# A change to a kernel

A Trainium2 kernel in Tile. Each change is traced through the code before it is run; then its result is given, and at the end why.

## The inputs

From the reference program:

~~~python
D_MODEL = 1024
BATCH = 1
SEQ = 256
DEPTH = 2
HEAD_DIM = 64
GLA_HEADS = 4
GLA_DK = 64
GLA_DV = 128
GLA_GATE_RANK = 16
GLA_GATE_NORM = 16.0
GLA_CHUNK = 64
MOBA_HEADS = 4
MOBA_BLOCK = 256
MOBA_TOPK = 3
MOBA_Q_CHUNK = 16
DSA_HEADS = 4
DSA_TOPK = 256
IDX_HEADS = 8
IDX_DIM = 64
DSA_Q_CHUNK = 64
ROPE_THETA = 500000.0
ROPE_FRACTION = 4
MIX_WIDTH = GLA_HEADS * GLA_DV + MOBA_HEADS * HEAD_DIM + DSA_HEADS * HEAD_DIM
N_EXPERTS = 16
N_GROUPS = 4
EXPERTS_PER_GROUP = N_EXPERTS // N_GROUPS
TOP_K = 2
D_FF = 512
DN_ALPHA = (2 * DEPTH) ** 0.25
DN_BETA = (8 * DEPTH) ** -0.25
LN_EPS = 1e-5
RMS_EPS = 1e-6
IN_WIDTHS = (
    GLA_HEADS * GLA_DK, GLA_HEADS * GLA_DK, GLA_HEADS * GLA_DV, GLA_GATE_RANK, GLA_HEADS * GLA_DV,
    MOBA_HEADS * HEAD_DIM, MOBA_HEADS * HEAD_DIM, MOBA_HEADS * HEAD_DIM,
    DSA_HEADS * HEAD_DIM, DSA_HEADS * HEAD_DIM, DSA_HEADS * HEAD_DIM,
    IDX_HEADS * IDX_DIM, IDX_DIM, IDX_HEADS,
)
IN_WIDTH = sum(IN_WIDTHS)
def setup_inputs(seed: int = 0) -> dict:
    key = jax.random.key(seed)
    ks = jax.random.split(key, 16)
    f32 = jnp.float32
    def normal(k, shape, scale):
        return jax.random.normal(k, shape, f32) * scale
    x = normal(ks[0], (BATCH, SEQ, D_MODEL), 1.0)
    offsets = jax.random.randint(ks[1], (BATCH, 1), 0, 4096, dtype=jnp.int32)
    positions = offsets + jnp.arange(SEQ, dtype=jnp.int32)[None, :]
    w_in = normal(ks[2], (DEPTH, D_MODEL, IN_WIDTH), D_MODEL ** -0.5)
    gla_gate_up = normal(ks[3], (DEPTH, GLA_GATE_RANK, GLA_HEADS * GLA_DK), GLA_GATE_RANK ** -0.5)
    gla_gate_bias = normal(ks[4], (DEPTH, GLA_HEADS * GLA_DK), 0.1)
    gla_norm_gain = 1.0 + normal(ks[5], (DEPTH, GLA_DV), 0.01)
    w_out = normal(ks[6], (DEPTH, MIX_WIDTH, D_MODEL), MIX_WIDTH ** -0.5 * DN_BETA)
    ln_mix_g = 1.0 + normal(ks[7], (DEPTH, D_MODEL), 0.01)
    ln_mix_b = normal(ks[8], (DEPTH, D_MODEL), 0.01)
    router_w = normal(ks[9], (D_MODEL, N_EXPERTS), D_MODEL ** -0.5)
    router_bias = normal(ks[10], (N_EXPERTS,), 0.01)
    w_expert_gate = normal(ks[11], (DEPTH, N_EXPERTS, D_MODEL, D_FF), D_MODEL ** -0.5)
    w_expert_up = normal(ks[12], (DEPTH, N_EXPERTS, D_MODEL, D_FF), D_MODEL ** -0.5)
    w_expert_down = normal(ks[13], (DEPTH, N_EXPERTS, D_FF, D_MODEL), D_FF ** -0.5 * DN_BETA)
    ln_ffn_g = 1.0 + normal(ks[14], (DEPTH, D_MODEL), 0.01)
    ln_ffn_b = normal(ks[15], (DEPTH, D_MODEL), 0.01)
    return {'x': x, 'positions': positions, 'w_in': w_in, 'gla_gate_up': gla_gate_up,
            'gla_gate_bias': gla_gate_bias, 'gla_norm_gain': gla_norm_gain, 'w_out': w_out,
            'ln_mix_g': ln_mix_g, 'ln_mix_b': ln_mix_b, 'router_w': router_w,
            'router_bias': router_bias, 'w_expert_gate': w_expert_gate,
            'w_expert_up': w_expert_up, 'w_expert_down': w_expert_down,
            'ln_ffn_g': ln_ffn_g, 'ln_ffn_b': ln_ffn_b}
def setup_inputs(seed=0):
    import zlib
    import numpy as np
    out = dict(_drawn_inputs(seed))
    spreads = {}
    factors = {'gla_norm_gain': 16.294}
    for name, (base, spread) in spreads.items():
        noise = np.random.default_rng([zlib.crc32(name.encode()), seed]).standard_normal(out[name].shape)
        drawn = base * np.exp(spread * noise) if base else spread * noise
        out[name] = __import__('jax').numpy.asarray(drawn.astype(out[name].dtype))
    for name, factor in factors.items():
        out[name] = (out[name] * factor).astype(out[name].dtype)
    return out
~~~

## The kernel

This version passes the check below. Parts that the changes do not touch are left out, as marked.

~~~python
import math
from contextlib import ExitStack
import concourse.bass as bass
import concourse.tile as tile
from concourse import mybir
from concourse._compat import with_exitstack
F32 = mybir.dt.float32
F32R = mybir.dt.float32r
BF = mybir.dt.bfloat16
I32 = mybir.dt.int32
AF = mybir.ActivationFunctionType
OP = mybir.AluOpType
AX = mybir.AxisListType
P = 128
D = 1024
KT = D // P
L = 256
NT = L // P
DEPTH = 2
IN_W = 3672
E = 16
FF = 512
CAP = 64
ALPHA = (2 * DEPTH) ** 0.25
LN_EPS = 1e-5
RMS_EPS = 1e-6
BIG = 1e30
SENT = -3e38
THETA = 500000.0
TWO_PI = 2.0 * math.pi
CHUNKS = {"I": ([(3088, 584)], (3, 3, 2), (292, 292)), "GV": ([(512, 528)], (3, 3, 2), (264, 264)),
          "GK": ([(0, 512)], (4, 4), (512,)), "S": ([(2320, 512)], (4, 4), (512,)),
          "V": ([(2064, 256), (2832, 256)], (4, 4), (512,)), "M": ([(1552, 512)], (4, 4), (512,)),
          "GG": ([(1040, 512)], (4, 4), (512,))}
ORDER = ("I", "M", "V", "GV", "S", "GK", "GG")
OUT_ORDER = (6, 4, 0, 2)
NFEED = 15
EXTRA = ((0, "g", 2, "44", 2), (1, "d", 1, "22", 6), (2, "u", 2, "22", 6), (0, "g", 3, "42", 9), (0, "u", 1, "44", 9),
         (0, "d", 3, "22", 9), (1, "u", 1, "22", 9))
N_T1 = 6
N_T2 = 18
N_T4 = 8
N_SM = 12
N_WS = 3
N_FIRST = 4
N_AHEAD = 4
LAG = 2000.0
TRIG = 8000.0
N_FILL = 2
N_LAST = 2
N_WARM = 8
N_WARM2 = 3
P_OVER = 6
N_P0 = 512
class Order:
    HOP = 100.0
    FAR = 170.0
    NEAR = {"PE": 0.0, "ACT": 0.0, "DVE": 125.0, "POOL": 100.0}
    SETS = {AF.Exp: 0, AF.Ln: 1, AF.Sigmoid: 2, AF.Silu: 3, AF.Sin: 4}
    def __init__(self, nc):
        self.nc = nc
        self.clk = {"PE": 0.0, "ACT": 0.0, "DVE": 0.0, "POOL": 0.0}
        self.ready = {}
        self.banks = [0.0] * 8
        self.held = {}
        self.tasks = []
        self.table = None
        self.pe = _Lane(self, nc.tensor, "PE")
        self.act = _Lane(self, nc.scalar, "ACT")
        self.dve = _Lane(self, nc.vector, "DVE")
        self.pool = _Lane(self, nc.gpsimd, "POOL")
    def when(self, aps):
        return max([self.ready[a.tensor.name][0] for a in aps if a.tensor.name in self.ready], default=0.0) + self.HOP
# ... lines 74 to 86 left out
    def mark(self, name, lane):
        self.ready[name] = (self.clk[lane], lane)
    def take(self, name):
        self.banks.remove(min(self.banks))
        self.held[name] = 0.0
    def free(self, *aps):
        for a in aps:
            self.banks.append(self.held.pop(a.tensor.name))
    def due(self, want):
        if want is None:
            return 0.0
        if isinstance(want, int):
            free = sorted(self.banks)
            return free[want - 1] + self.HOP if len(free) >= want else None
        if isinstance(want, float):
# ... lines 102 to 111 left out
    def spawn(self, gen):
        t = [gen, None]
        if self._step(t):
            self.tasks.append(t)
    def _step(self, t):
        try:
            t[1] = next(t[0])
            return True
        except StopIteration:
            return False
    def poll(self):
        moved = True
        while moved:
            moved = False
            for t in list(self.tasks):
                d = self.due(t[1])
                if d is not None and d <= self.clk["PE"]:
                    if not self._step(t):
                        self.tasks.remove(t)
                    moved = True
                    break
# ... lines 133 to 149 left out
    def __init__(self, order, eng, lane):
        self.o, self.e, self.lane = order, eng, lane
    def cost(self, name, out, ins, kw, scalars=0):
        def free(a):
            n = 1
            for s in a.shape[1:]:
                n *= s
            return n
# ... lines 158 to 196 left out
def trunk_kernel(ctx, tc, x, positions, w_in, gate_up, gate_bias, norm_gain, w_out, ln_mix_g, ln_mix_b,
                 router_w, router_bias, w_eg, w_eu, w_ed, ln_ffn_g, ln_ffn_b, out, manual=True, dbg=None):
    nc = tc.nc
    cp = ctx.enter_context(tc.tile_pool(name="cp", bufs=1))
    fp = ctx.enter_context(tc.tile_pool(name="fp", bufs=NFEED))
    wp = ctx.enter_context(tc.tile_pool(name="wp", bufs=1))
    pp = ctx.enter_context(tc.tile_pool(name="pp", bufs=8, space=bass.MemoryType.PSUM))
    ctx.enter_context(tc.manual_schedule())
    od = Order(nc)
    pe, act, dve, pool = od.pe, od.act, od.dve, od.pool
    def dram(a, off, *dims):
        return bass.AP(tensor=a.tensor, offset=a.offset + off, ap=[list(d) for d in dims])
    def bank(name="ps"):
        b = pp.tile([P, 512], F32, name=name, tag="ps")
        od.take(b.tensor.name)
        return b
    def t2(name, shape=(P, 512), dt=F32):
        return wp.tile(list(shape), dt, name=name, tag="t2", bufs=N_T2)
    def t4(name, shape, dt=F32):
        return wp.tile(list(shape), dt, name=name, tag="t4", bufs=N_T4)
    def t1(name, shape, dt=F32):
        return wp.tile(list(shape), dt, name=name, tag="t1", bufs=N_T1)
    def sm(name, n, dt=F32, parts=P):
        return wp.tile([parts, n], dt, name=name, tag="sm", bufs=N_SM)
    def hT4(name, dt):
        return t4(name, (P, 4, L), dt)
    specs = []
    def w_cols(arr, layer, rows, width, r0, nk, cols):
        o = 0
        res = []
        for c, n in cols:
            res.append(((slice(0, nk), slice(o, o + n)), dram(arr, layer * rows * width + r0 * P * width + c,
                                                              [width, P], [P * width, nk], [1, n])))
            o += n
        return res, nk, o
    def w_pair(arr, l, p, rows, width, r0, nk):
        res = []
        for i in range(2):
            res.append(((slice(i * nk, i * nk + nk), slice(0, width)),
                        dram(arr, (l * E + 2 * p + i) * rows * width + r0 * P * width,
                             [width, P], [P * width, nk], [1, width])))
        return res, 2 * nk, width
    for l in range(DEPTH):
        for key in ORDER:
            cols, groups, _ = CHUNKS[key]
            k0 = 0
            for i, nk in enumerate(groups):
                specs.append(((l, key, i), w_cols(w_in, l, D, IN_W, k0, nk, cols)))
                k0 += nk
        for k0 in OUT_ORDER:
            specs.append(((l, "O", k0), w_cols(w_out, l, D, D, k0, 2, [(0, D)])))
        for p in range(E // 2):
            for nm, arr in (("g", w_eg), ("u", w_eu)):
                for i in range(4):
                    specs.append(((l, nm, p, i), w_pair(arr, l, p, D, FF, 2 * i, 2)))
            for k in range(4):
                u = w_pair(w_ed, l, p, FF, D, k, 1)
                if (p, k) == (E // 2 - 1, 3):
                    u = [((slice(0, 2), slice(512 * n, 512 * n + 512)),
                          dram(w_ed, ((l * E + 2 * p) * FF + k * P) * D + 512 * n, [D, P], [FF * D, 2], [1, 512]))
                         for n in range(2)], 2, D
                specs.append(((l, "d", p, k), u))
    feed = {}
    issued = [0]
    extra = {(l, nm, p, i) for l in range(DEPTH) for p, nm, i, _, _ in EXTRA}
    known = dict(specs)
    def more_extra(l, step):
        for p, nm, i, where, when in EXTRA:
            if when == step:
                parts, nk, w = known[l, nm, p, i]
                ts = []
                for (_, src), tag in zip(parts, where):
                    if tag == "4":
                        t = t4("wx", (P, D))
                        nc.sync.dma_start(t.rearrange("p (a n) -> p a n", n=w), src)
                        ts += [t[:, 0:512], t[:, 512:1024]]
                    else:
                        for j in range(2):
                            ts.append(t2("wx"))
                            nc.sync.dma_start(ts[-1], src[:, j] if nk == 4 else src[:, 0, 512 * j:512 * j + 512])
                feed[l, nm, p, i] = ts
    def more(n=1):
        for _ in range(n):
            while issued[0] < len(specs) and specs[issued[0]][0] in extra:
                issued[0] += 1
            if issued[0] >= len(specs):
                return
            key, (parts, nk, w) = specs[issued[0]]
            issued[0] += 1
            t = fp.tile([P, nk, w], F32, name="wf", tag="wf")
            for (ks, cs), src in parts:
                nc.sync.dma_start(t[:, ks, cs], src)
            feed[key] = t
    def tap(name, ap):
        if dbg is not None and name in dbg:
            nc.sync.dma_start(dbg[name], ap)
    h = []
    for t in range(NT):
        z = t4("h", (P, D))
        for n in range(2):
            nc.sync.dma_start(z[:, 512 * n:512 * n + 512], dram(x, t * P * D + 512 * n, [D, P], [1, 512]))
        h.append(z)
        more(1)
        od.ready[z.tensor.name] = (3500.0 + 3900.0 * t, "SP")
        od.ready[feed[specs[t][0]].tensor.name] = (5900.0 + 3900.0 * t, "SP")
    def lnvec(arr, l, name):
        g = t4(name, (P, D))
        nc.gpsimd.dma_start(g[0:1], dram(arr, l * D, [D, 1], [1, D]))
        nc.gpsimd.partition_broadcast(g, g[0:1])
        return g
    posi = cp.tile([P, NT], I32, name="posi")
    nc.scalar.dma_start(posi, dram(positions, 0, [1, P], [P, NT]))
    lnr = t1("lnr", (6 * KT + DEPTH, P))
    rw = cp.tile([P, KT, E], F32, name="rw")
    rb = cp.tile([P, E], F32, name="rb")
    gup = cp.tile([17, 256], F32, name="gup")
    def gate_weights(l):
        nc.sync.dma_start(gup[0:16], dram(gate_up, l * 16 * 256, [256, 16], [1, 256]))
        nc.sync.dma_start(gup[16:17], dram(gate_bias, l * 256, [256, 1], [1, 256]))
    more(N_FIRST)
    for i, (arr, l) in enumerate(((ln_mix_g, 0), (ln_mix_b, 0), (ln_mix_g, 1), (ln_mix_b, 1),
                                  (ln_ffn_g, 0), (ln_ffn_b, 0))):
        nc.sync.dma_start(lnr[i * KT:(i + 1) * KT], dram(arr, l * D, [P, KT], [1, P]))
    nc.sync.dma_start(lnr[6 * KT:6 * KT + DEPTH], dram(norm_gain, 0, [P, DEPTH], [1, P]))
    nc.sync.dma_start(rw, dram(router_w, 0, [E, P], [P * E, KT], [1, E]))
    nc.sync.dma_start(rb, dram(router_bias, 0, [0, P], [1, E]))
    gate_weights(0)
    more(NFEED - 2 - N_FIRST)
    ones = cp.tile([P, P], F32, name="ones")
    nc.gpsimd.memset(ones, 1.0)
    ident = cp.tile([P, P], F32, name="ident")
    nc.gpsimd.affine_select(out=ident, in_=ones, pattern=[[-1, P]], compare_op=OP.is_equal, fill=0.0,
                            base=0, channel_multiplier=1)
    madd = cp.tile([P, L], F32, name="madd")
    nc.gpsimd.memset(madd, 0.0)
    nc.gpsimd.affine_select(out=madd[:, P:], in_=madd[:, P:], pattern=[[-1, P]], compare_op=OP.is_ge,
                            fill=-BIG, base=0, channel_multiplier=1)
    triu = cp.tile([P, P], F32, name="triu")
    nc.gpsimd.affine_select(out=triu, in_=ones, pattern=[[1, P]], compare_op=OP.is_ge, fill=0.0,
                            base=0, channel_multiplier=-1)
    nc.gpsimd.memset(triu[0:64, 64:128], 0.0)
    trium = cp.tile([P, P], I32, name="trium")
    nc.gpsimd.tensor_copy(trium, triu)
    strict = cp.tile([P, P], BF, name="strict")
    strf = t1("strf", (P, P))
    nc.gpsimd.affine_select(out=strf, in_=ones, pattern=[[1, P]], compare_op=OP.is_gt, fill=0.0,
                            base=0, channel_multiplier=-1)
    nc.gpsimd.tensor_copy(strict, strf)
    ones_b = cp.tile([P, P], BF, name="ones_b")
    nc.gpsimd.tensor_copy(ones_b, ones)
    iota = cp.tile([P, CAP], F32, name="iota")
    nc.gpsimd.iota(iota, pattern=[[1, CAP]], base=0, channel_multiplier=0, allow_small_or_imprecise_dtypes=True)
    pref = cp.tile([P, E], F32, name="pref")
    nc.gpsimd.iota(pref, pattern=[[-1, E]], base=E, channel_multiplier=0, allow_small_or_imprecise_dtypes=True)
    below = cp.tile([P, 4, 4], I32, name="below")
    bel = sm("bel", 16)
    nc.gpsimd.affine_select(out=bel.rearrange("p (a j) -> p a j", j=4), in_=ones[:, 0:16].rearrange("p (a j) -> p a j", j=4),
                            pattern=[[1, 4], [-1, 4]], compare_op=OP.is_gt, fill=0.0, base=0, channel_multiplier=0)
    nc.gpsimd.tensor_copy(below.rearrange("p a j -> p (a j)"), bel)
    mhalf = cp.tile([P, 8], F32, name="mhalf")
    nc.gpsimd.memset(mhalf, -0.5)
    rc = cp.tile([P, NT, 16], F32, name="rc")
    rs = cp.tile([P, NT, 2, 8], F32, name="rs")
    def trig_tables():
        def free():
            return od.clk["DVE"] <= od.clk["PE"] + 300
# ... lines 363 to 370 left out
        yield free
        turns = sm("turns", 16)
        dve.tensor_scalar(turns, ang[:, 0:16], 1.0 / TWO_PI, None, op0=OP.mult)
        turni = sm("turni", 16, I32)
        dve.tensor_copy(turni, turns)
        dve.tensor_copy(turns, turni)
        yield free
# ... lines 378 to 385 left out
        def wrapped(a, n):
            dve.tensor_scalar(wrap[:, 0:n], a, math.pi, -TWO_PI, op0=OP.is_gt, op1=OP.mult)
            dve.tensor_add(a, a, wrap[:, 0:n])
# ... lines 389 to 405 left out
    def mm(o, a, b, start=True, stop=True):
        pe.matmul(o, a, b, start=start, stop=stop, skip_group_check=True)
    def tr(o, i):
        pe.transpose(o, i, ident[:i.shape[0], :i.shape[0]])
    cols = cp.tile([P, 6 * KT + DEPTH], F32, name="cols")
    lnT = cols[:, 0:6 * KT].rearrange("p (l g k) -> p l g k", l=3, g=2)
    rwc = cp.tile([P, KT, 2 * E], F32, name="rwc")
    nc.gpsimd.memset(rwc, 0.0)
    fold = cp.tile([P, E], F32, name="fold")
# ... lines 415 to 419 left out
    rbe = cp.tile([P, E], F32, name="rbe")
# ... lines 421 to 434 left out
        b_ = bank("rw")
# ... lines 436 to 444 left out
    def rope(y, off, nh, t):
        v = y[:, off:off + nh * 64].rearrange("p (h d) -> p h d", d=64)
        sw = bass.AP(tensor=y.tensor, offset=y.offset + off + 8, ap=[y.ap[0], [64, nh], [-8, 2], [1, 8]])
        ra = wp.tile([P, 128], F32, name="ra", tag="rp", bufs=2)[:, 0:nh * 16].rearrange("p (h j) -> p h j", h=nh)
        rb_ = wp.tile([P, 128], F32, name="rb", tag="rp", bufs=2)[:, 0:nh * 16].rearrange("p (h j) -> p h j", h=nh)
        dve.tensor_mul(ra, v[:, :, 0:16], rc[:, t, None, :].to_broadcast([P, nh, 16]))
        dve.tensor_mul(rb_.rearrange("p h (a j) -> p h a j", a=2), sw,
                       rs[:, t, None, :, :].to_broadcast([P, nh, 2, 8]))
        dve.tensor_add(v[:, :, 0:16], ra, rb_)
    def warm(n):
        b_ = bank("warm")
        for i in range(n):
            mm(b_[:, 0:L], ident, madd)
        od.free(b_)
    def split(ps, hi, lo, eng=dve, scale=None):
        if scale is not None:
            act.activation(hi, ps, AF.Copy, scale=scale)
            eng.scalar_tensor_tensor(lo, ps, scale, hi.bitcast(F32), op0=OP.mult, op1=OP.subtract)
            return
        act.activation(hi, ps, AF.Copy)
        eng.tensor_sub(lo, ps, hi.bitcast(F32))
    class Pieces:
        def __init__(self, plan, ahead):
            self.plan, self.ahead, self.made, self.i, self.j = plan, ahead, {}, 0, 0
            self.left = {}
            for key, _, _, _ in plan:
                self.left[key] = self.left.get(key, 0) + 1
        def fill(self, eng=dve):
            while self.i < len(self.plan) and self.i < self.j + self.ahead:
# ... lines 474 to 485 left out
                self.i += 1
        def next(self):
            self.fill()
            r = self.made.pop(self.j)
            self.j += 1
            return r
    def ln_stats(mv, st):
        dve.bn_aggr(mv[:, 0:2], st)
        dve.tensor_scalar(mv[:, 2:3], mv[:, 1:2], LN_EPS, None, op0=OP.add)
        pool.tensor_tensor(mv[:, 3:4], mv[:, 2:3], mhalf[:, 0:1], op=OP.pow)
# ... lines 496 to 536 left out
        b_ = bank("pv")
# ... lines 538 to 553 left out
    def weight_pieces(l):
        plan = []
        for key in ORDER:
            _, groups, cols = CHUNKS[key]
            for i, nk in enumerate(groups):
                plan += [((l, key, i), kk, cols[0] * j, n) for kk in range(nk) for j, n in enumerate(cols)]
        for k0 in OUT_ORDER:
            plan += [((l, "O", k0), kk, 512 * n, 512) for kk in range(2) for n in range(2)]
        return Pieces(plan, N_WS)
    def halves(l):
        return [hT4("hhi", F32R) for _ in range(2)], [hT4("hlo", F32R) for _ in range(2)]
    def split_t(l, t, z, hhi, hlo, affine, halves=(0, 1)):
        for kk in halves:
# ... lines 567 to 601 left out
        def leave(t, c0, c1, q):
            q.dma_start(dram(out, t * P * D + c0, [D, P], [1, c1 - c0]), z[t][:, c0:c1])
# ... lines 604 to 624 left out
    for l in range(DEPTH):
        done = set()
        def project(widths, res, first):
            yield 2 * len(widths)
            ps = [[bank("pj") for _ in widths] for _ in range(NT)]
# ... lines 630 to 659 left out
        def indexer(ps):
# ... lines 661 to 663 left out
            for t in range(NT):
                yq = t2("yq")
                yk = wp.tile([P, P], F32, name="yk", tag="yk", bufs=2)
# ... lines 667 to 734 left out
        def decays(ps):
# ... lines 736 to 790 left out
            done.add("decays")
        def project_gk(res):
            yield 2
            bq, bk = bank("gq"), bank("gk")
# ... lines 795 to 807 left out
        def linear(bq, bk):
# ... lines 809 to 847 left out
            S = []
# ... lines 849 to 897 left out
            done.add("og")
        def qk(ps, res, key):
            qkT = t4("qkT", (P, 4, L))
            ys = []
# ... lines 902 to 921 left out
        def values(ps):
            for t in range(NT):
                v = t2("v")
                act.activation(v, ps[t][0], AF.Copy)
                od.free(ps[t][0])
                vt.append(v)
            done.add("v")
            yield vt
        mixS, mixM, mixG = [], [], []
        def attend(key, deps, res, v0, madds, mixed):
            yield lambda: all(d in done for d in deps)
            yield [res[0]] + list(madds) + vt
            yield from softmax_pv(done, res[0], vt, v0, madds, mixed)
# ... lines 935 to 959 left out
        def out_mm(t, n, ah, al, w, first, last):
            sl = slice(t * P, (t + 1) * P)
            mm(po[t][n], ah[:, sl], w[0], start=first, stop=False)
            mm(po[t][n], ah[:, sl], w[1], start=False, stop=False)
            mm(po[t][n], al[:, sl], w[0], start=False, stop=last)
# ... lines 965 to 1026 left out
        mvs, pls = [sm("mv", 5) for _ in range(NT)], []
        def close_mix(late):
            zT = [hT4("zT", F32) for _ in range(2)]
            sts = [sm("st", 12).rearrange("p (a b) -> p a b", a=2) for _ in range(NT)]
            lgs, lsb = {}, {}
            def add_in(t, n):
                zs = h[t][:, 512 * n:512 * n + 512]
                dve.scalar_tensor_tensor(zs, zs, ALPHA, po[t][n], op0=OP.mult, op1=OP.add)
                od.free(po[t][n])
            def stat(t, n):
                dve.bn_stats(sts[t][:, n], h[t][:, 512 * n:512 * n + 512])
            def turned(t, kk):
                b_ = bank("tr")
                b3 = b_.rearrange("p (a n) -> p a n", a=4)
                for k in range(4):
                    tr(b3[:, k], h[t][:, (4 * kk + k) * P:(4 * kk + k + 1) * P])
                act.activation(zT[kk][:, :, t * P:(t + 1) * P], b3, AF.Copy)
                od.free(b_)
            def logits(t, kk):
                if kk == 0:
                    lgs[t] = bank("lgT")
                for j in range(4):
                    mm(lgs[t][32 * j:32 * j + 32, 0:P], rwc[:, 4 * kk + j], zT[kk][:, j, t * P:(t + 1) * P],
                       start=kk == 0, stop=kk == 1)
                if kk == 1:
                    lsb[t] = t1("lsb", (P, P))
                    act.activation(lsb[t], lgs[t][:, 0:P], AF.Copy)
                    od.free(lgs[t])
            def summed(t):
                pls.append(bank("lg"))
                mm(pls[t][:, 0:E], lsb[t], fold)
            def late_mm(n):
                for n_, ah, al, w, last in late:
                    if n_ == n:
                        out_mm(1, n, ah, al, w, False, last)
# ... lines 1062 to 1086 left out
        for i in range(2):
            tap(f"mS{l}{i}", mixS[i].bitcast(F32))
            tap(f"mM{l}{i}", mixM[i].bitcast(F32))
            tap(f"mG{l}{i}", mixG[i].bitcast(F32))
        od.run()
        more_extra(l, 9)
        lg = sm("lg", 32)
        for t in range(NT):
            dve.scalar_tensor_tensor(lg[:, t * E:(t + 1) * E], pls[t][:, 0:E], mvs[t][:, 3:4], rbe,
                                     op0=OP.mult, op1=OP.add)
            od.free(pls[t])
        sc = sm("sc", 32)
        act.activation(sc, lg, AF.Sigmoid)
        for t in range(NT):
            act.activation(h[t], h[t], AF.Identity, scale=mvs[t][:, 3:4], bias=mvs[t][:, 4:5])
        z = []
        def residual():
            g1, b1 = lnvec(ln_mix_g, l, "g1"), lnvec(ln_mix_b, l, "b1")
            z.extend(t4("z", (P, D)) for _ in range(NT))
            for t in range(NT):
                pool.tensor_mul(z[t], h[t], g1)
                pool.tensor_add(z[t], z[t], b1)
                tap(f"hm{l}{t}", z[t])
        warm(N_WARM)
        sel = sm("sel", 32)
        sel3 = sel.rearrange("p (t e) -> p t e", t=NT)
        sel4 = sel.rearrange("p (g e) -> p g e", e=4)
        dve.tensor_add(sel3, sc.rearrange("p (t e) -> p t e", t=NT), rb[:, None, :].to_broadcast([P, NT, E]))
        sums = sm("sums", 48).rearrange("p (g n) -> p g n", n=6)
        dve.tensor_add(sums[:, :, 0:2], sel4[:, :, 0:2], sel4[:, :, 2:4])
        dve.tensor_add(sums[:, :, 2:4], sel4[:, :, 0::2], sel4[:, :, 1::2])
        rev = bass.AP(tensor=sel.tensor, offset=sel.offset + 3, ap=[sel.ap[0], [4, 8], [-1, 2]])
        dve.tensor_add(sums[:, :, 4:6], sel4[:, :, 0:2], rev)
        gt, ge = (t1(nm, (P, 8, 4, 4)) for nm in ("gt", "ge"))
        xa, xj = (sel4[:, :, :, None].to_broadcast([P, 8, 4, 4]), sel4[:, :, None, :].to_broadcast([P, 8, 4, 4]))
        gs = sm("gs", 8)
# ... lines 1123 to 1128 left out
        at = sm("at", 8)
# ... lines 1130 to 1148 left out
        dve.tensor_add(pos, pos, pc[:, 0:32])
        comb = sm("comb", 32)
        comb3 = comb.rearrange("p (t e) -> p t e", t=NT)
        def slots(p):
            G = t1("G", (P, NT, 2, CAP))
            for t in range(NT):
                ps_ = pos[:, t * E + 2 * p:t * E + 2 * p + 2][:, :, None].to_broadcast([P, 2, CAP])
                dve.tensor_tensor(G[:, t], iota[:, None, :].to_broadcast([P, 2, CAP]), ps_, op=OP.is_equal)
            return G
        def gather(p, G):
            xT = t4("xT", (P, KT, P))
            for kk in range(2):
                b_ = bank("xT")
                b3 = b_.rearrange("p (a n) -> p a n", a=4)
                for k in range(4):
                    for t in range(NT):
                        mm(b3[:, k], h[t][:, (4 * kk + k) * P:(4 * kk + k + 1) * P],
                           G[:, t].rearrange("p a b -> p (a b)"), start=t == 0, stop=t == NT - 1)
                for k in range(4):
                    g_, c_ = lnT[:, l, 0, 4 * kk + k:4 * kk + k + 1], lnT[:, l, 1, 4 * kk + k:4 * kk + k + 1]
                    if kk == 0:
                        act.activation(xT[:, 4 * kk + k], b3[:, k], AF.Identity, scale=g_, bias=c_)
                    else:
                        dve.tensor_scalar(xT[:, 4 * kk + k], b3[:, k], g_, c_, op0=OP.mult, op1=OP.add)
                od.free(b_)
            return xT
        def weights(p, G):
            Gw = t1("Gw", (P, NT, 2, CAP))
            for t in range(NT):
                cs_ = comb[:, t * E + 2 * p:t * E + 2 * p + 2][:, :, None].to_broadcast([P, 2, CAP])
                dve.tensor_mul(Gw[:, t], G[:, t], cs_)
            return Gw
        def by_slot(Gw):
            b_ = bank("sT")
            for t in range(NT):
                tr(b_[:, t * P:(t + 1) * P], Gw[:, t].rearrange("p a b -> p (a b)"))
            sT = t1("sT", (P, L), F32R)
            ws = sm("ws", 1)
            dve.tensor_scalar(sT, b_[:, 0:L], 0.0, None, op0=OP.is_gt)
            dve.tensor_reduce(ws, b_[:, 0:L], AX.X, OP.add)
            od.free(b_)
            return sT, ws
        def place(b_, t, n, yt, sT, parts=(0, 1), start=True):
            for i in parts:
                mm(b_, sT[:, t * P:(t + 1) * P], yt[n][i], start=start and i == 0, stop=i == 1)
        def scatter(p, yt, sT):
            for t in range(NT):
                for n in range(2):
                    b_ = bank("sc")
                    place(b_, t, n, yt, sT)
                    zs = z[t][:, 512 * n:512 * n + 512]
                    if p == 0:
                        dve.scalar_tensor_tensor(zs, zs, ALPHA, b_,
                                                 op0=OP.mult, op1=OP.add)
                    else:
                        dve.tensor_add(zs, zs, b_)
                    od.free(b_)
        def overflow():
            with tc.If(rmax > CAP):
                hTo = [hT4("hTo", F32) for _ in range(2)]
                for t in range(NT):
                    for kk in range(2):
                        b_ = bank("tr")
                        b3 = b_.rearrange("p (a n) -> p a n", a=4)
                        for k in range(4):
                            tr(b3[:, k], h[t][:, (4 * kk + k) * P:(4 * kk + k + 1) * P])
                        for k in range(4):
                            act.activation(hTo[kk][:, k, t * P:(t + 1) * P], b3[:, k], AF.Identity,
                                           scale=lnT[:, l, 0, 4 * kk + k:4 * kk + k + 1],
                                           bias=lnT[:, l, 1, 4 * kk + k:4 * kk + k + 1])
                        od.free(b_)
                for e in range(E):
                    gu = {}
                    for nm, arr in (("g", w_eg), ("u", w_eu)):
                        for t in range(NT):
                            gu[nm, t] = bank("gu")
                        for k in range(KT):
                            w = t2("wo")
                            nc.gpsimd.dma_start(w, dram(arr, ((l * E + e) * D + k * P) * FF, [FF, P], [1, FF]))
                            for t in range(NT):
                                mm(gu[nm, t], hTo[k // 4][:, k % 4, t * P:(t + 1) * P], w,
                                   start=k == 0, stop=k == KT - 1)
                    aTs = []
                    for t in range(NT):
                        av = t2("act")
                        act.activation(av, gu["g", t], AF.Silu)
                        dve.tensor_mul(av, av, gu["u", t])
                        od.free(gu["g", t], gu["u", t])
                        b_ = bank("aT")
                        b3 = b_.rearrange("p (a n) -> p a n", a=4)
                        for f in range(4):
                            tr(b3[:, f], av[:, f * P:(f + 1) * P])
                        aT = t2("actT", (P, 4, P))
                        act.activation(aT, b3, AF.Copy)
                        od.free(b_)
                        aTs.append(aT)
                    for n in range(2):
                        py = [bank("y") for _ in range(NT)]
                        for k in range(4):
                            w = t2("wo")
                            nc.gpsimd.dma_start(w, dram(w_ed, ((l * E + e) * FF + k * P) * D + 512 * n, [D, P], [1, 512]))
                            for t in range(NT):
                                mm(py[t], aTs[t][:, k], w, start=k == 0, stop=k == 3)
                        for t in range(NT):
                            zs = z[t][:, 512 * n:512 * n + 512]
                            dve.scalar_tensor_tensor(zs, py[t], over[:, t * E + e:t * E + e + 1], zs,
                                                     op0=OP.mult, op1=OP.add)
                        od.free(*py)
        G = slots(0)
        xT = gather(0, G)
        dve.tensor_mul(comb, hot, sc)
        den = sm("den", NT)
        dve.tensor_reduce(den, comb3, AX.X, OP.add)
        dve.reciprocal(den, den)
        dve.tensor_mul(comb3, comb3, den[:, :, None].to_broadcast([P, NT, E]))
        over = sm("over", 32)
        dve.scalar_tensor_tensor(over, pos, float(CAP), comb, op0=OP.is_ge, op1=OP.mult)
# ... lines 1266 to 1269 left out
        dve.tensor_copy(cnti, cnt)
        late = None
        rmax = None
        for p in range(E // 2):
            gu = []
            for nm in ("g", "u"):
                b_ = bank("gu")
                for i in range(4):
                    u = feed.pop((l, nm, p, i))
                    for k in (2 * i, 2 * i + 1):
                        for e in range(2):
                            mm(b_[64 * e:64 * e + 64], xT[:, k, 64 * e:64 * e + 64], u[2 * e + k % 2] if type(u) is list else u[:, 2 * e + k % 2],
                               start=k == 0, stop=k == KT - 1)
                    if type(u) is not list:
                        more()
                gu.append(b_)
                if nm == "g":
                    av = t2("act")
                    act.activation(av, b_, AF.Silu)
                    Gw = weights(p, G)
                    if p + 1 < E // 2:
                        G = slots(p + 1)
            if p == 0:
                residual()
            dve.tensor_mul(av, av, gu[1])
            od.free(*gu)
            sT, ws = by_slot(Gw)
            if p + 1 < E // 2 and p != P_OVER:
                xT = gather(p + 1, G)
            b_ = bank("aT")
            b3 = b_.rearrange("p (a n) -> p a n", a=4)
            for f in range(4):
                tr(b3[:, f], av[:, f * P:(f + 1) * P])
            aT = t2("actT", (P, 4, P))
            act.activation(aT, b3, AF.Copy)
            od.free(b_)
            if late:
                scatter(*late)
            if p == E // 2 - 1:
                sb = {}
                for n in range(2):
                    sb[0, n] = bank("sc")
                    mm(sb[0, n], ident, z[0][:, 512 * n:512 * n + 512], start=True, stop=False)
            py = [bank("y") for _ in range(2)]
            for k in range(4):
                u = feed.pop((l, "d", p, k))
                for n in range(2):
                    for e in range(2):
                        mm(py[n][64 * e:64 * e + 64], aT[:, k, 64 * e:64 * e + 64],
                           u[2 * e + n] if type(u) is list else u[:, e, 512 * n:512 * n + 512],
                           start=k == 0, stop=k == 3)
                if type(u) is not list:
                    more()
            yt = [[t2("yt", dt=F32R) for _ in range(2)] for _ in range(2)]
            for n in range(2):
                split(py[n], *yt[n], scale=ws)
            od.free(*py)
            late = p, yt, sT
            if p == P_OVER:
                xT = gather(p + 1, G)
                scatter(*late)
                late = None
                overflow()
                g2, b2 = lnvec(ln_ffn_g, l, "g2"), lnvec(ln_ffn_b, l, "b2")
                if l + 1 < DEPTH:
                    gate_weights(l + 1)
            if p == 0:
                rmax = nc.values_load(cnti[0:1, 0:1], min_val=0, max_val=L)
        last = l == DEPTH - 1
        if not last:
            pieces = weight_pieces(l + 1)
            hhi, hlo = halves(l + 1)
            pieces.ahead = N_FILL
            pieces.fill(pool)
        _, yt, sT = late
        for t, n, i in ((0, 0, 0), (1, 0, None), (0, 0, 1), (0, 1, 0), (1, 0, 0), (1, 0, 1), (0, 1, 1), (1, 1, None),
                        (1, 1, 0), (1, 1, 1)):
# ... lines 1347 to 1349 left out
            else:
                place(sb[t, n], t, n, yt, sT, (i,), False)
        if last:
            finish(z, sb, g2, b2)
            break
        warm(N_WARM2)
        def close(t, z, hhi, hlo, nxt=l + 1, sb=sb, g2=g2, b2=b2):
            st = sm("st", 12).rearrange("p (a b) -> p a b", a=2)
            mv = sm("mv", 5)
            for n in range(2):
                yield sb[t, n]
                yield "DVE", 100.0
                dve.bn_stats(st[:, n], sb[t, n])
            ln_stats(mv, st)
            yield mv
            if t == 0:
                for n in range(2):
                    c = slice(512 * n, 512 * n + 512)
                    dve.scalar_tensor_tensor(z[:, c], sb[t, n], mv[:, 0:1], g2[:, c], op0=OP.subtract, op1=OP.mult)
                    dve.scalar_tensor_tensor(z[:, c], z[:, c], mv[:, 3:4], b2[:, c], op0=OP.mult, op1=OP.add)
                    od.free(sb[t, n])
                    od.spawn(split_t(nxt, t, z, hhi, hlo, None, (n,)))
                    yield "DVE", 100.0
            else:
                dve.tensor_scalar(mv[:, 4:5], mv[:, 0:1], mv[:, 3:4], -1.0, op0=OP.mult, op1=OP.mult)
                for n in range(2):
                    act.activation(z[:, 512 * n:512 * n + 512], sb[t, n], AF.Identity, scale=mv[:, 3:4], bias=mv[:, 4:5])
                    od.free(sb[t, n])
                begun.add(("st", nxt))
                od.spawn(split_t(nxt, t, z, hhi, hlo, 2, (1,)))
                yield from split_t(nxt, t, z, hhi, hlo, 2, (0,))
                yield lambda: f"hT{nxt}{t}1" in od.ready
                pool.tensor_mul(z, z, g2)
                pool.tensor_add(z, z, b2)
        for t in range(NT):
            od.spawn(close(t, z[t], hhi, hlo))
        h = z
_INS = ['x', 'positions', 'w_in', 'gla_gate_up', 'gla_gate_bias', 'gla_norm_gain', 'w_out', 'ln_mix_g', 'ln_mix_b',
        'router_w', 'router_bias', 'w_expert_gate', 'w_expert_up', 'w_expert_down', 'ln_ffn_g', 'ln_ffn_b']
def kernel(**inputs):
    import numpy as _np
    import concourse.bacc as _bacc
    from concourse.bass_utils import run_bass_kernel_spmd as _run
    nc = _bacc.Bacc("TRN2", target_bir_lowering=False, num_devices=1)
    arrays, args = {}, []
    for name in _INS:
        a = _np.ascontiguousarray(inputs[name])
        arrays[f"in_{name}_dram"] = a
        args.append(nc.dram_tensor(f"in_{name}_dram", a.shape, mybir.dt.from_np(a.dtype), kind="ExternalInput").ap())
    args.append(nc.dram_tensor("out_0_dram", (1, L, D), F32, kind="ExternalOutput").ap())
# ... lines 1400 to 1404 left out
~~~

## The check

Each version is built for the chip and then run in the instruction-level simulator with its race detector on. The run must end, and the outputs must be finite and agree with the reference within bounds. A version can fail by a data race, a semaphore race, a deadlock, NaN or inf, wrong values, a read of memory that it has not written, or a refusal by the build. The simulator fills memory that was never written with NaN and refuses most reads of bytes that still belong to an earlier tile. Tile gives a tile its slot at its first write; tiles of one tag take their slots in the order in which the code first writes them, while other ready work may be reordered; a deadlock over slots is found when the kernel is built. The race detector takes semaphore waits and drains, with what follows from them, as order. Queue order serves between TensorE's matmuls and transposes, except in the row-tile case below; on another engine it does not order a compute instruction's write after an earlier compute instruction's read, whatever the distance. It also counts as data races, when nothing orders them, two engines on one PSUM bank and 32-partition quadrant, reads included; two matmuls from different row tiles of one tiling mode into one bank and quadrant; and two Pool instructions in which different Q7 cores both read or both write the same 16 partitions, the cores being counted from each operand's start partition. A wait on an engine's compute instruction covers its earlier compute instructions. Most reads of SBUF or PSUM bytes last written under another tensor's name are refused, padding included.

## Change 1, to the kernel above

~~~diff
--- before.py
+++ after.py
@@ -35,22 +35,27 @@
 ORDER = ("I", "M", "V", "GV", "S", "GK", "GG")
 OUT_ORDER = (6, 4, 0, 2)
 NFEED = 15
-EXTRA = ((0, "g", 2, "44", 2), (1, "d", 1, "22", 6), (2, "u", 2, "22", 6), (0, "g", 3, "42", 9), (0, "u", 1, "44", 9),
-         (0, "d", 3, "22", 9), (1, "u", 1, "22", 9))
-N_T1 = 6
-N_T2 = 18
+EXTRA = ((2, "u", 0, "44", 2), (2, "d", 1, "22", 6), (0, "d", 3, "22", 7), (1, "d", 2, "22", 7), (1, "g", 3, "44", 9),
+         (0, "g", 2, "42", 9), (1, "u", 0, "22", 9))
+N_T1 = 4
+N_T2 = 20
 N_T4 = 8
 N_SM = 12
-N_WS = 3
+N_WS = 5
 N_FIRST = 4
-N_AHEAD = 4
+N_AHEAD = 6
 LAG = 2000.0
 TRIG = 8000.0
-N_FILL = 2
+N_FILL = 1
 N_LAST = 2
 N_WARM = 8
 N_WARM2 = 3
 P_OVER = 6
+OVER_AT = 1
+LANES = "AAAA", "AADD"
+V_AT = "u"
+P_VEC1 = 4, 1
+P_VEC2 = 5, 2
 N_P0 = 512
 class Order:
     HOP = 100.0
@@ -299,11 +304,12 @@
         more(1)
         od.ready[z.tensor.name] = (3500.0 + 3900.0 * t, "SP")
         od.ready[feed[specs[t][0]].tensor.name] = (5900.0 + 3900.0 * t, "SP")
-    def lnvec(arr, l, name):
-        g = t4(name, (P, D))
-        nc.gpsimd.dma_start(g[0:1], dram(arr, l * D, [D, 1], [1, D]))
-        nc.gpsimd.partition_broadcast(g, g[0:1])
-        return g
+    def lnvecs(arrs, l):
+        t = fp.tile([P, 2, D], F32, name="vec", tag="wf")
+        for i, arr in enumerate(arrs):
+            nc.gpsimd.dma_start(t[0:1, i], dram(arr, l * D, [D, 1], [1, D]))
+            nc.gpsimd.partition_broadcast(t[:, i], t[0:1, i])
+        return t[:, 0], t[:, 1]
     posi = cp.tile([P, NT], I32, name="posi")
     nc.scalar.dma_start(posi, dram(positions, 0, [1, P], [P, NT]))
     lnr = t1("lnr", (6 * KT + DEPTH, P))
@@ -1100,13 +1106,12 @@
         for t in range(NT):
             act.activation(h[t], h[t], AF.Identity, scale=mvs[t][:, 3:4], bias=mvs[t][:, 4:5])
         z = []
-        def residual():
-            g1, b1 = lnvec(ln_mix_g, l, "g1"), lnvec(ln_mix_b, l, "b1")
-            z.extend(t4("z", (P, D)) for _ in range(NT))
-            for t in range(NT):
-                pool.tensor_mul(z[t], h[t], g1)
-                pool.tensor_add(z[t], z[t], b1)
-                tap(f"hm{l}{t}", z[t])
+        def residual(t, n):
+            c = slice(512 * n, 512 * n + 512)
+            r = t2("res")
+            dve.scalar_tensor_tensor(r, h[t][:, c], ALPHA, g1[:, c], op0=OP.mult, op1=OP.mult)
+            dve.scalar_tensor_tensor(r, b1[:, c], ALPHA, r, op0=OP.mult, op1=OP.add)
+            dve.tensor_add(z[t][:, c], z[t][:, c], r)
         warm(N_WARM)
         sel = sm("sel", 32)
         sel3 = sel.rearrange("p (t e) -> p t e", t=NT)
@@ -1155,7 +1160,7 @@
                 ps_ = pos[:, t * E + 2 * p:t * E + 2 * p + 2][:, :, None].to_broadcast([P, 2, CAP])
                 dve.tensor_tensor(G[:, t], iota[:, None, :].to_broadcast([P, 2, CAP]), ps_, op=OP.is_equal)
             return G
-        def gather(p, G):
+        def gather(p, G, between=None, lanes=None):
             xT = t4("xT", (P, KT, P))
             for kk in range(2):
                 b_ = bank("xT")
@@ -1166,11 +1171,13 @@
                            G[:, t].rearrange("p a b -> p (a b)"), start=t == 0, stop=t == NT - 1)
                 for k in range(4):
                     g_, c_ = lnT[:, l, 0, 4 * kk + k:4 * kk + k + 1], lnT[:, l, 1, 4 * kk + k:4 * kk + k + 1]
-                    if kk == 0:
+                    if (lanes or ("AAAA", "DDDD"))[kk][k] == "A":
                         act.activation(xT[:, 4 * kk + k], b3[:, k], AF.Identity, scale=g_, bias=c_)
                     else:
                         dve.tensor_scalar(xT[:, 4 * kk + k], b3[:, k], g_, c_, op0=OP.mult, op1=OP.add)
                 od.free(b_)
+                if kk == 0 and between:
+                    between()
             return xT
         def weights(p, G):
             Gw = t1("Gw", (P, NT, 2, CAP))
@@ -1191,15 +1198,16 @@
         def place(b_, t, n, yt, sT, parts=(0, 1), start=True):
             for i in parts:
                 mm(b_, sT[:, t * P:(t + 1) * P], yt[n][i], start=start and i == 0, stop=i == 1)
-        def scatter(p, yt, sT):
-            for t in range(NT):
+        def scatter(p, yt, sT, tiles=range(NT)):
+            if p == 0:
+                z.extend(t4("z", (P, D)) for _ in range(NT))
+            for t in tiles:
                 for n in range(2):
                     b_ = bank("sc")
                     place(b_, t, n, yt, sT)
                     zs = z[t][:, 512 * n:512 * n + 512]
                     if p == 0:
-                        dve.scalar_tensor_tensor(zs, zs, ALPHA, b_,
-                                                 op0=OP.mult, op1=OP.add)
+                        act.activation(zs, b_, AF.Copy)
                     else:
                         dve.tensor_add(zs, zs, b_)
                     od.free(b_)
@@ -1282,6 +1290,10 @@
                                start=k == 0, stop=k == KT - 1)
                     if type(u) is not list:
                         more()
+                    if (p, nm, i) == (P_OVER + 1, "g", OVER_AT):
+                        overflow()
+                    if p == P_OVER and nm == V_AT:
+                        residual(i // 2, i % 2)
                 gu.append(b_)
                 if nm == "g":
                     av = t2("act")
@@ -1289,27 +1301,37 @@
                     Gw = weights(p, G)
                     if p + 1 < E // 2:
                         G = slots(p + 1)
-            if p == 0:
-                residual()
             dve.tensor_mul(av, av, gu[1])
             od.free(*gu)
             sT, ws = by_slot(Gw)
-            if p + 1 < E // 2 and p != P_OVER:
-                xT = gather(p + 1, G)
-            b_ = bank("aT")
-            b3 = b_.rearrange("p (a n) -> p a n", a=4)
-            for f in range(4):
-                tr(b3[:, f], av[:, f * P:(f + 1) * P])
-            aT = t2("actT", (P, 4, P))
-            act.activation(aT, b3, AF.Copy)
-            od.free(b_)
-            if late:
-                scatter(*late)
+            def turn():
+                b_ = bank("aT")
+                b3 = b_.rearrange("p (a n) -> p a n", a=4)
+                for f in range(4):
+                    tr(b3[:, f], av[:, f * P:(f + 1) * P])
+                aT = t2("actT", (P, 4, P))
+                act.activation(aT, b3, AF.Copy)
+                od.free(b_)
+                made.append(aT)
+            made = []
             if p == E // 2 - 1:
                 sb = {}
                 for n in range(2):
                     sb[0, n] = bank("sc")
                     mm(sb[0, n], ident, z[0][:, 512 * n:512 * n + 512], start=True, stop=False)
+                    if n == 0:
+                        turn()
+            elif p == P_OVER:
+                scatter(*late, (0,))
+                turn()
+                scatter(*late, (1,))
+            elif late:
+                xT = gather(p + 1, G)
+                turn()
+                scatter(*late)
+            else:
+                xT = gather(p + 1, G, turn)
+            aT, = made
             py = [bank("y") for _ in range(2)]
             for k in range(4):
                 u = feed.pop((l, "d", p, k))
@@ -1319,18 +1341,21 @@
                            u[2 * e + n] if type(u) is list else u[:, e, 512 * n:512 * n + 512],
                            start=k == 0, stop=k == 3)
                 if type(u) is not list:
-                    more()
+                    if (p, k) == P_VEC1:
+                        g1, b1 = lnvecs((ln_mix_g, ln_mix_b), l)
+                    elif (p, k) == P_VEC2:
+                        g2, b2 = lnvecs((ln_ffn_g, ln_ffn_b), l)
+                    else:
+                        more()
             yt = [[t2("yt", dt=F32R) for _ in range(2)] for _ in range(2)]
             for n in range(2):
                 split(py[n], *yt[n], scale=ws)
             od.free(*py)
             late = p, yt, sT
             if p == P_OVER:
-                xT = gather(p + 1, G)
-                scatter(*late)
+                xT = gather(p + 1, G, lambda: scatter(p, yt, sT), LANES)
                 late = None
-                overflow()
-                g2, b2 = lnvec(ln_ffn_g, l, "g2"), lnvec(ln_ffn_b, l, "b2")
+                more()
                 if l + 1 < DEPTH:
                     gate_weights(l + 1)
             if p == 0:
@@ -1383,6 +1408,7 @@
                 pool.tensor_add(z, z, b2)
         for t in range(NT):
             od.spawn(close(t, z[t], hhi, hlo))
+        more()
         h = z
 _INS = ['x', 'positions', 'w_in', 'gla_gate_up', 'gla_gate_bias', 'gla_norm_gain', 'w_out', 'ln_mix_g', 'ln_mix_b',
         'router_w', 'router_bias', 'w_expert_gate', 'w_expert_up', 'w_expert_down', 'ln_ffn_g', 'ln_ffn_b']
~~~

### Trace

1. Hunks in order.
- Constants: new `EXTRA` set; `N_T1` 6→4, `N_T2` 18→20, `N_WS` 5, `N_AHEAD` 6, `N_FILL` 1; new `OVER_AT`, `LANES`, `V_AT`, `P_VEC1`, `P_VEC2`.
- `lnvecs`: one `[P, 2, D]` tile of tag "wf" replaces two "t4" tiles.
- `residual(t, n)`: VectorE, new "t2" tile `r`, adds into `z`.
- `gather`: engine per `k` from `lanes`; a `between` hook after `kk == 0`.
- `scatter`: `z` is allocated at `p == 0` and written by a ScalarE copy; `tiles` argument.
- Expert loop: `overflow()` moves to p=7, "g", i=1; `residual` runs at p=6, "u".
- `turn()` wraps the `aT` transposes; new order per p.
- Down loop: `lnvecs` replaces `more()` at (4,1) and (5,2).
- p=6 tail: `gather` with `LANES` and `scatter` between; an added `more()`; another at layer end.

2. Space. "t1" tiles are at most 1 KiB per partition (`G`: 2·2·64·4 = 1024 bytes), so two fewer slots free 2 KiB. Two more "t2" slots cost 4 KiB. `vec` is 8192 bytes, equal to the "O" feed tile `[P, 2, 1024]`. Growth is about 2 KiB, plus whatever `N_WS` sizes; `fill` is left out, so the total cannot be formed.

3. Arithmetic of `z`. Before: z = ALPHA·(h·g1+b1) + the placed sums. Now `scatter(0, …)`, issued at p=1, writes `zs` for t=0,1 and n=0,1 by `AF.Copy`, covering all of `z`. `residual(i // 2, i % 2)` for i=0..3 gives (0,0),(0,1),(1,0),(1,1), each adding ALPHA·h·g1 + ALPHA·b1. `g1` is bound at p=4, before p=6. Is every pair scattered once? Pairs 0..4 at p=1..5, pair 5 by the two calls at p=6, pair 6 by the lambda, pair 7 by the closing `place`. `late` is None at p=7 and the first branch takes it. `tiles=(0,)` occurs only with pair 5, so `z.extend` runs once. The sum is unchanged.

4. Readers of `z` and `h` at p=7. `overflow()` adds into `z` at "g", i=1, before `mm(sb[0, n], ident, z[0]…)`. `rmax` is loaded at p=0. Banks around it: the open "gu" bank plus at most four "gu" banks inside, then fewer; under 8. The open group's bank is its own tile, so the inner `start=True` matmuls clear other banks only.

5. "t1" with 4 slots; write order G0, Gw0, G1, sT0, Gw1, G2, sT1, Gw2, G3, sT2.
- At sT0: Gw0, G1, sT0 live; G0 is done after `weights`.
- At G2: sT0 (read by `scatter` later in p=1), G1 (last read by Gw1, just before), Gw1, G2: four.
- At sT1: sT0, Gw1, G2, sT1 live, G1 released: four exactly.
- At Gw2: sT1, G2, Gw2; sT0 was scattered in p=1. G3 makes four, sT2 reuses G2's slot.
- p=6: sT5, Gw6, G7, sT6: four. p=7: G7, Gw7, sT7.
The printed loop fits. `gt`, `ge` readers and other "t1" uses are left out.

6. "t4" with 8 slots. Step 9 extras take three ("44", "42"), step 2 takes two ("44"). With `h[0]`, `h[1]` and xT0 that is 8. At p=0 `gather(1, …)` needs a ninth tile: xT0 and the (0,"g",2) tile are finished by then. At p=1, xT2 and `z[0]`, `z[1]`: live are h×2, (2,"u",0)×2, xT2, z×2 = 7. This closes.

7. "wf" with 15 slots. Before, each pop was followed by one `more()`. Now (4,1) and (5,2) give the freed slot to `vec`. `g1` is last read at p=6 "u", and the `more()` at the p=6 tail follows it. `g2` is read in `close`, whose tasks are only spawned when the final `more()` is issued. That load needs `vec`'s slot or another. If slots are taken as freed, it waits for `close`, and its tile is the fifteenth ahead, needed late. `close` reads no feed tile in the printed lines. The `nc.sync` queue could hold behind it; `run` and `fill` are left out. A slot deadlock is possible, not shown.

8. `lnvecs` operands. The GpSimd DMA writes `t[0:1, i]`, 4096 bytes on partition 0; `partition_broadcast` fills `t[:, i]` from start partition 0, all SBUF. Both halves are written under `vec` before any read. `residual` takes two SBUF inputs from partition 0, same quadrant.

9. `LANES = "AAAA", "AADD"` at p=6. For kk=0 all four reads of `b3[:, k]` are on ScalarE. For kk=1: k=0,1 are `act.activation(xT[:, 4], b3[:, 0])`, `(xT[:, 5], b3[:, 1])`; k=2,3 are `dve.tensor_scalar(xT[:, 6], b3[:, 2])`, `(xT[:, 7], b3[:, 3])`. `b_` is `[P, 512]` fp32, one bank; `b3[:, k]` is columns 128k..128k+127 on all 128 partitions, so all four quadrants. This is the only place where two engines read one `xT` bank with no data link. The Trainium skill, PSUM — Partial Sum Buffer, states that a ScalarE read with a VectorE read of one bank and quadrant collides, disjoint columns included.

10. Does anything order them? Data: both sides wait on the matmuls; outputs are disjoint slices of `xT`; scalars come from `lnT`, written long before. VectorE's preceding instructions are the scatter adds of pair 6, which wait on TensorE `place` matmuls, which waited on `split`'s ScalarE copies, all earlier than the k=0,1 activations. So no data edge covers them. Tile, however, tracks bank overlap: any two-engine pair on the same bank within one tensor is serialised, reads included. Both reads here are within the one tile `b_`. That puts a wait of the k=2 VectorE read on the k=1 ScalarE read, and a wait on that instruction covers k=0. `tc.manual_schedule()` is entered; the kernel has no semaphore of its own, so Tile still generates the waits. The suspicion closes on that tracker.

11. Other bank pairs. `scatter` at p=0 reads its "sc" bank on ScalarE only. `split` links ScalarE and VectorE through `hi`. `turn()` inside `gather` at p=0 takes a separate bank; at p=7 banks are sb[0,0], aT, sb[0,1], py×2, below 8. `aT, = made` finds one tile on each of the four branches.

12. `EXTRA`. Steps used are now 2, 6, 7, 9; step 7 is new. If `more_extra(l, 7)` were never called, `feed.pop((l, "d", 0, 3))` would fail at build; the calls other than step 9 are left out. "t2" extras: 4 at step 6, 8 at step 7, 2+4 at step 9, so 18 of 20 at p=0. With `av` and `aT`: (0,"g",2) frees two before `av` is written, leaving 16, then `av`, `aT` 18. After down, (0,"d",3) frees four: 12 + `aT` finished + four `yt` = 16. At p=1 (1,"u",0) frees four more. The loop fits; with 12 slots held from step 7 the left-out code that follows has 8.

13. Weighing. No fault is certain in the printed lines. Values, banks and the printed slot counts close. The riskiest new access is the mixed ScalarE/VectorE read of the kk=1 `xT` bank; it should close because both reads lie in the single tile from `bank("xT")`. Next are slot deadlocks in "t1", "t2" or "wf" through left-out code, then space. The forecast is a pass, with a deadlock at build the likeliest alternative.

Verdict before the run: it passes the check (chance of passing: 62 in 100).

### Result

The version deadlocked.

~~~text
DeadlockException: Deadlock detected!
Tile tr_3127 (needed by I-3124, BassTileConditionalBlock from kernel.py::1215) is waiting for a slot of tag 'ps' of pool 'pp' (bufs=8); only 1 of that tag's slots is held (by gu_3111), but this control-flow block can't start until as many are free as its body uses.
If the tiles on a line above must be live at the same time, raise bufs= for their tag or give some of them another tag.
  line 1426, in kernel: with tile.TileContext(nc) as tc:
~~~

## Trying a fix

The message says that the conditional block needing `tr_3127` cannot start: of tag 'ps' (bufs=8) one slot is held, by `gu_3111`, and the block wants as many free as its body uses. The body of `overflow()` writes `tr`, `gu`, `aT` and `y` banks far beyond eight in all, so it likely wants all 8. The new call at `(p, nm, i) == (P_OVER + 1, "g", OVER_AT)` stands inside an open group: matmuls of i=0,1 have written the bank, those of i=2,3 and the Silu follow the block. Each waits for the other. A repair can put the block where no bank is live. Between "g" and "u", `av` would hold a 't2' slot, and the body writes more than 20 't2' tiles. Before p=7's first `bank("gu")`, neither is held.

~~~diff
--- before.py
+++ after.py
@@ -52,5 +52,4 @@
 N_WARM2 = 3
 P_OVER = 6
-OVER_AT = 1
 LANES = "AAAA", "AADD"
 V_AT = "u"
@@ -1280,4 +1279,6 @@
         rmax = None
         for p in range(E // 2):
+            if p == P_OVER + 1:
+                overflow()
             gu = []
             for nm in ("g", "u"):
@@ -1291,6 +1292,4 @@
                     if type(u) is not list:
                         more()
-                    if (p, nm, i) == (P_OVER + 1, "g", OVER_AT):
-                        overflow()
                     if p == P_OVER and nm == V_AT:
                         residual(i // 2, i % 2)
~~~

At the start of p=7 all earlier banks have had their last read, and `av`, `aT`, `yt` and `res` of p=6 are finished, so 'ps' and 't2' can empty. Tag 't4' holds `h` twice, `z` twice and `xT`, leaving three for the two `hTo` tiles. `z` is complete before the block adds to it. A second fault may show: the "wf" load at layer end, which waits for `vec`, or slots in left-out code. A pass is likelier than not. Chance of passing: 72 in 100.

The patched version passed the check.

The run confirms that the block can start at the head of p=7, and the "wf" load at layer end, feared in the forecast, completes; neither the "wf" load nor the `LANES` hunk was tested alone, and the patched version was not run on a chip. The patch cures the fault for the check. It gives up `OVER_AT` and the placing inside the group. By the same count the place after `late = None` at p=6 should serve too, but that was not run. The try's "`z` is complete" goes too far: at the head of p=7 pair 7 is still to be added, by the closing `place`.

## Why change 1 failed

The rule comes from the message: as it puts it, this control-flow block can't start until as many slots of tag 'ps' are free as its body uses, so its tiles are not counted one at a time. Before the change, `overflow()` followed `od.free(*py)`, `gather` and `scatter(*late)`, where every earlier bank had its last reader issued and none lived across the block.

On a chip. The build stops while the instructions are being ordered, so no program exists and nothing reaches a chip.

The trace in hindsight. Step 4 visited the place and closed it wrongly: "the open "gu" bank plus at most four "gu" banks inside, then fewer; under 8." It counted peak liveness as for straight-line code, taking the body of a `tc.If` to claim slots one at a time. The new call site stood between `start=k == 0` and `stop=k == KT - 1` of `b_`. The block is scheduled as one unit, so a slot held across it deserved an open question. Step 13 repeated the error with "banks and the printed slot counts close" and named "t1", "t2" and "wf" for a deadlock, but not "ps". The patched version kept the rest of the change and passed, so the closure of step 10 held in that run, and the "wf" deadlock that step 7 left open did not occur.

To carry over. When a `tc.If` block moves, list for each tag allocated inside it the tiles live across the new call site: as the message puts it, the block can't start until as many are free as its body uses, so a body that cycles through a whole tag, as this one does through 'ps', can deadlock on a single tile held across it.
